# A change to a kernel

A Trainium2 kernel in raw Bass. Each change is traced through the code before it is run; then its result is given, and at the end why.

## The inputs

From the reference program:

~~~python
D_MODEL = 1024
BATCH = 1
SEQ = 1024
DEPTH = 1
GRID_W = 64
CTX_LEN = 256
EPS = 1e-6
RET_HEADS = 4
RET_QK_DIM = 128
RET_V_DIM = 256
RET_QK_WIDTH = RET_HEADS * RET_QK_DIM
RET_V_WIDTH = RET_HEADS * RET_V_DIM
RET_CHUNK = 128
ROPE_BASE = 10000.0
HY_WIDTH = 512
HY_SHORT = 3
HY_POS_DIM = 33
HY_BANDS = (HY_POS_DIM - 1) // 2
HY_FFN = 64
HY_DECAY_TARGET = 1e-2
HY_FAST_PCT = 0.3
HY_SLOW_PCT = 1.5
N_GROUPS = 4
EXPERTS_PER_GROUP = 8
N_EXPERTS = N_GROUPS * EXPERTS_PER_GROUP
TOP_K = 2
EXPERT_HIDDEN = 512
MOE_BLOCK = 128
IN_WIDTH = 2 * RET_QK_WIDTH + 2 * RET_V_WIDTH + 3 * HY_WIDTH + 2 * D_MODEL
IN_SPLITS = (RET_QK_WIDTH, 2 * RET_QK_WIDTH, 2 * RET_QK_WIDTH + RET_V_WIDTH, 2 * RET_QK_WIDTH + 2 * RET_V_WIDTH, 2 * RET_QK_WIDTH + 2 * RET_V_WIDTH + 3 * HY_WIDTH, 2 * RET_QK_WIDTH + 2 * RET_V_WIDTH + 3 * HY_WIDTH + D_MODEL)
MLA_HEADS = 8
QK_NOPE = 64
QK_ROPE = 32
V_DIM = 64
Q_LORA = 384
KV_LORA = 256
Q_BLOCK = 128
MLA_OUT = MLA_HEADS * V_DIM
def setup_inputs(seed=0):
    out = dict(first_inputs(seed))
    for name, value in second_inputs(seed + 1).items():
        if name != "x":
            out[name + "_2"] = value
    return out
def setup_inputs(seed=0):
    import zlib
    import numpy as np
    out = dict(_drawn_inputs(seed))
    spreads = {}
    factors = {'hy_conv_b': 4.084,
     'hy_ffn_b1': 6.079,
     'hy_ffn_freq': 5.954,
     'hy_ffn_b2': 4.314,
     'router_group_b': 4.868,
     'router_expert_b': 4.748,
     'q_norm_g_2': 8.0,
     'kv_norm_g_2': 4.656,
     'k_k_2': 39.064,
     'k_a_2': 3.049,
     'lnx_g_2': 20.345,
     'lnx_b_2': 44.181,
     'gate_b_2': 6.03,
     'router_group_b_2': 12.191,
     'router_expert_b_2': 16.449,
     'norm_final_g_2': 7.869,
     'norm_ffn_g_2': 5.235}
    for name, (base, spread) in spreads.items():
        noise = np.random.default_rng([zlib.crc32(name.encode()), seed]).standard_normal(out[name].shape)
        drawn = base * np.exp(spread * noise) if base else spread * noise
        out[name] = jnp.asarray(drawn.astype(out[name].dtype))
    for name, factor in factors.items():
        out[name] = (out[name] * factor).astype(out[name].dtype)
    return out
~~~

## The kernel

This version passes the check below. Parts that the changes do not touch are left out, as marked.

~~~python
import concourse.bass as bass
from concourse import mybir
from contextlib import ExitStack
import numpy as np
F32 = mybir.dt.float32
I32 = mybir.dt.int32
U32 = mybir.dt.uint32
ALU = mybir.AluOpType
ACT = mybir.ActivationFunctionType
AXX = mybir.AxisListType.X
P = 128
D = 1024
KT = D // P
SEQ = 1024
CTX = 256
HALF = 512
EPS = 1e-6
class Named:
# ... lines 19 to 33 stand in the diff
    def sems(self, *names):
        new = [self.nc.alloc_semaphore(name=f"{self.phase}_{n}") for n in names]
        self.own.extend(new)
        return new
    def block(self):
        return self.stack.enter_context(self.nc.Block())
    @staticmethod
    def retire(nc):
        nc.clear_and_free_semaphores(Mem.spent)
        nc.all_engine_barrier()
        Mem.spent = []
# ... lines 45 to 47 left out
VECS = [("norm1_g", 8), ("norm2_g", 8), ("b_in", 52), ("hy_conv_w", 36), ("hy_conv_b", 12), ("hy_skip", 4),
        None,
        ("ada_b", 48), ("c", 8), ("c_ctx", 8), ("q_norm_g_2", 3), ("kv_norm_g_2", 2), ("k_k_2", 4), ("k_a_2", 4),
        ("r_k_2", 4), ("lnx_g_2", 4), ("lnx_b_2", 4), ("gate_b_2", 16), ("norm_mix_g_2", 8), ("norm_ffn_g_2", 8),
# ... lines 52 to 63 left out
def vec(cols, name, n=0):
    return cols[:, PLACES[name][0] + n:PLACES[name][0] + n + 1]
# ... lines 66 to 73 left out
    def _(gp):
        for n, (dst, src) in enumerate(pairs):
            gp.dma_start(dst, src).then_inc(asided, 16)
            if n >= needed - 1:
                gp.wait_ge(asided, 16 * (n + 1))
    return asided
class Chain:
    def __init__(self, eng, sem, i=None, per=0):
        self.eng, self.sem, self.i, self.per, self.n = eng, sem, i, per, 0
    def __call__(self, ins):
        self.n += 1
        ins.then_inc(self.sem, 1)
        self.eng.wait_ge(self.sem, self.n if self.i is None else self.i * self.per + self.n)
# ... lines 87 to 90 left out
def rows_to_tiles(ap):
    return ap.rearrange("l (k p) n -> p (l k) n", p=P)
def experts_to_tiles(ap):
    return ap.rearrange("l e (k p) n -> p (l e) k n", p=P)
def phase_norm(nc, name, X, ntiles, outT, scale, shift, K, src=None, y_dram=None):
    SLOTS = 4
    with Mem(nc, name) as m:
        sq = m.sb("sq", [P, 2, D])
        ys = m.sb("y", [P, SLOTS, D])
        ss = m.sb("ss", [P, ntiles, 4])
        bk = m.banks(8)
        summed, rooted, inv, yok, turned, evac0, evac1 = m.sems("summed", "rooted", "inv", "yok", "turned", "evac0", "evac1")
        xin = m.sems(*[f"xin{t}" for t in range(ntiles)])
        ysaved = m.sems(*[f"ysaved{s}" for s in range(SLOTS)])
        b = m.block()
        tok = lambda t: slice(t * P, (t + 1) * P)
        @b.sync
        def _(sp):
            if src is not None:
                for t in range(ntiles):
                    sp.dma_start(X[:, t, :], src[tok(t), :]).then_inc(xin[t], 16)
            if y_dram is not None:
                for t in range(ntiles):
                    sp.wait_ge(yok, t + 1)
                    sp.dma_start(y_dram[tok(t), :], ys[:, t % SLOTS, :]).then_inc(ysaved[t % SLOTS], 16)
                for s in range(SLOTS):
                    sp.wait_ge(ysaved[s], 16 * (ntiles // SLOTS))
        @b.scalar
        def _(act):
            for t in range(ntiles + 2):
                if t < ntiles:
# ... lines 122 to 125 left out
                    act.activation(sq[:, t % 2, :], X[:, t, :], ACT.Square, accum_out=ss[:, t, 0:1]).then_inc(summed, 1)
                    act.wait_ge(summed, t + 1)
                    act.activation(ss[:, t, 1:2], ss[:, t, 0:1], ACT.Sqrt, scale=1.0 / D, bias=K.eps[:, 0:1]).then_inc(rooted, 1)
# ... lines 129 to 165 left out
def phase_proj_T(nc, name, w, kt, xT, ntiles, unroll, evac, uses_dve=False, ntok=SEQ):
    with Mem(nc, name) as m:
        wt = m.sb("w", [P, unroll, kt, P])
# ... lines 169 to 171 left out
        bk = m.banks(nb)
# ... lines 173 to 178 left out
        def _(sp):
            with sp.Fori(0, steps) as i:
                for s in range(unroll):
                    sp.wait_ge(wfree, i * unroll + (s + 1))
                    sp.dma_start(wt[:, s, :, :], w[:, :, bass.ds(i * (unroll * P) + s * P, P)]).then_inc(wfull[s], 16)
# ... lines 184 to 197 left out
        wait = (lambda e, sem, n: e.wait_ge(sem, n)) if uses_dve else hold
# ... lines 199 to 209 left out
def phase_proj_N(nc, name, w, kt, xT, tok0, ntok_tiles, ngroups, width, evac, uses_dve=False, unroll=2, aside=(), before=()):
    with Mem(nc, name) as m:
        wt = m.sb("w", [P, unroll, kt, width])
        T = ntok_tiles
        nb = min(8, T)
        bk = m.banks(nb)
# ... lines 216 to 221 left out
        def _(sp):
            for dst, src in before:
                sp.dma_start(dst, src).then_inc(came, 16)
            with sp.Fori(0, steps) as i:
                for s in range(unroll):
                    sp.wait_ge(wfree, i * unroll + (s + 1))
                    sp.dma_start(wt[:, s, :, :], w[:, :, bass.ds(i * (unroll * width) + s * width, width)])\
                      .then_inc(wfull[s], 16)
# ... lines 230 to 245 left out
        wait = (lambda e, sem, n: e.wait_ge(sem, n)) if uses_dve else hold
# ... lines 247 to 271 left out
        def _(sp):
            sp.dma_start(z[:, :], flat(I["ret_decay_logit"]).rearrange("(a n) -> a n", a=1).to_broadcast([P, 8])).then_inc(come, 16)
            sp.dma_start(pos[:, :, :], I["k_pos"]).then_inc(come, 16)
            sp.dma_start(cpos[:, :], I["k_cpos"]).then_inc(come, 16)
# ... lines 276 to 306 left out
def phase_ctx(nc, I, K, R, hcT, w_in):
    with Mem(nc, "ctx") as m:
# ... lines 309 to 312 left out
        bk = m.banks(8)
        w0, w1, w2, done, ev, kds, st = m.sems("w0", "w1", "w2", "done", "ev", "kds", "st")
# ... lines 315 to 317 left out
        def _(sp):
            sp.dma_start(w[:, 0, :, :], w_in[:, :, 512:1024]).then_inc(w0, 16)
            sp.dma_start(w[:, 1, :, :], w_in[:, :, 1024:1536]).then_inc(w1, 16)
            sp.dma_start(bias[:, :], I["b_in"][:, 512:2048].to_broadcast([P, 1536])).then_inc(w2, 16)
            sp.dma_start(w[:, 2, :, :], w_in[:, :, 1536:2048]).then_inc(w2, 16)
# ... lines 323 to 358 left out
def phase_qk(nc, I, K, w, xT, qk, bcol):
    with Mem(nc, "qk") as m:
        wt = m.sb("w", [P, 2, KT, P])
# ... lines 362 to 365 left out
        bk = m.banks(8)
# ... lines 367 to 372 left out
        def _(sp):
            sp.dma_start(cs[:, :, :], I["k_rope1"]).then_inc(come, 16)
            sp.dma_start(rot[:, :], I["k_rot1"]).then_inc(come, 16)
            with sp.Fori(0, STEPS) as i:
                for s in range(2):
                    sp.wait_ge(wfree, i * 2 + (s + 1))
                    sp.dma_start(wt[:, s, :, :], w[:, :, bass.ds(i * 256 + s * P, P)]).then_inc(wfull[s], 16)
        @b.gpsimd
        def _(gp):
            gp.memset(sc[:, 0:RH], 1.0).then_inc(scale_ok, 1)
            gp.memset(sc[:, RH:], KSCALE).then_inc(scale_ok, 1)
# ... lines 384 to 404 left out
        def _(act):
            act.sem_inc(evac, 4)
            with act.Fori(0, STEPS) as i:
                for s in range(2):
                    for h in range(2):
                        hold(act, done, i * 4 + (2 * s + h + 1))
                        act.activation(one(qk[:, bass.ds(i * 2 + s, 1), h * HALF:(h + 1) * HALF]), bk[2 * s + h][:, :], ACT.Identity,
                                       bias=K.cols[:, bass.ds(i * 2 + (s + bcol), 1)]).then_inc(evac, 1)
        @b.vector
        def _(dve):
# ... lines 415 to 417 left out
            with dve.Fori(0, STEPS) as i:
                then = Chain(dve, chain, i, 2)
                for s in range(2):
                    q = one(qk[:, bass.ds(i * 2 + s, 1), :])
                    scale = sc[:, bass.ds(i * 2 + s, 1)]
# ... lines 423 to 438 left out
        on = m.sb("on", [P, NCH, RV])
# ... lines 440 to 442 left out
        bk = m.banks(8)
# ... lines 444 to 451 left out
        def _(gp):
            with gp.Fori(0, RH) as h:
                hold(gp, scored, h * 8 + 1)
                gp.tensor_copy(qr[:, 1, :], head(qk, h, 4)).then_inc(taken, 1)
                hold(gp, qdone, h * 2 + 1)
                gp.tensor_copy(qr[:, 0, :], head(qk, h)).then_inc(taken, 1)
# ... lines 458 to 547 left out
C = 512
# ... lines 549 to 556 left out
    NT = SEQ // P
# ... lines 558 to 567 left out
        w1 = m.sb("w1", [33, 64])
        w2 = m.sb("w2", [64, 64])
        w3 = m.sb("w3", [64, 2 * C])
# ... lines 571 to 578 left out
        bk = m.banks(8)
# ... lines 580 to 583 left out
        come, browed, lin, chain, sine, mm, decs, fls, abss, sums = m.sems(
            "come", "browed", "lin", "chain", "sine", "mm", "decs", "fls", "abss", "sums")
# ... lines 586 to 589 left out
        def _(sp):
            sp.dma_start(K.ident[:, :], I["k_eye"]).then_inc(loaded, 16)
            sp.dma_start(adasum[:, :], I["k_adasum"]).then_inc(loaded, 16)
            sp.wait_ge(zeroed, 1)
            for name, n in vectors:
                g, r = divmod(PLACES[name][0], P)
                sp.dma_start(rows[r:r + n, g, :], flat(I[name]).rearrange("(n p) -> n p", p=P)).then_inc(loaded, 16)
# ... lines 597 to 754 left out
def phase_forward_norm(nc, I, K, fl, rn, he, ho, H, src, outT, scale, shift):
    NT, XS, YS, FB = SEQ // P, 3, 3, 6
    with Mem(nc, "fwdnorm") as m:
# ... lines 758 to 760 left out
        ys = m.sb("y", [P, YS, D])
        sq = m.sb("sq", [P, D])
        ss = m.sb("ss", [P, NT, 4])
        bk = m.banks(8)
        fb, nb = bk[0:FB], bk[FB:8]
        full = m.sems("full0", "full1")
        xin = m.sems(*[f"xin{n}" for n in range(XS)])
        evac = m.sems("evac0", "evac1")
        scaled, hes, mm, copied, outs = m.sems("scaled", "hes", "mm", "copied", "outs")
        summed, rooted, inv, yok, turned = m.sems("summed", "rooted", "inv", "yok", "turned")
        b = m.block()
        tok = lambda t: slice(t * P, (t + 1) * P)
# ... lines 773 to 839 left out
        def _(dve):
# ... lines 841 to 846 left out
            def normed(t):
# ... lines 848 to 880 left out
def phase_forward(nc, name, I, cos_in, sin_in, H, prod=None, y=None):
    with Mem(nc, name) as m:
# ... lines 883 to 886 left out
        bk = m.banks(8)
        full = m.sems("full0", "full1")
        mm, free, copied, outs, chain = m.sems("mm", "free", "copied", "outs", "chain")
        b = m.block()
        @b.sync
        def _(sp):
            for kt in range(4):
                if kt >= 2:
                    sp.wait_ge(mm, 4 * (kt - 1))
                sp.dma_start(tab[:, kt % 2, :, :], I["k_fwd"][kt].rearrange("p (a n) -> p a n", n=P)).then_inc(full[kt % 2], 16)
# ... lines 897 to 909 left out
        def _(act):
            for kt in range(4):
                for j in range(2):
                    act.wait_ge(mm, 4 * kt + (2 if j == 0 else 4))
                    if kt:
                        act.wait_ge(outs, kt)
                    act.activation(odd[:, j, :], bk[kt % 2 * 4 + 1 + 2 * j][:, :], ACT.Copy).then_inc(copied, 1)
# ... lines 917 to 944 left out
        bk = m.banks(8)
# ... lines 946 to 948 left out
        def _(dve):
            for c in range(4):
                dve.tensor_tensor(xc[:, 4 + c, :], xc[:, 4 + c, :], xc[:, 8 + c, :], ALU.mult).then_inc(z, 1)
            for n in range(8):
                dve.wait_ge(tr, 4 * n + 4)
                dve.tensor_copy(zn[:, n, :], bk[n][:, :])
        @b.tensor
        def _(pe):
            pe.wait_ge(z, 4)
            for par in range(2):
                for mt in range(4):
                    for c in range(4):
                        src = xc[:, 4 + c, :].rearrange("p (n two) -> p two n", two=2)[:, par, mt * P:(mt + 1) * P]
                        pe.transpose(bk[par * 4 + mt][:, c * P:(c + 1) * P], src, K.ident[:, :]).then_inc(tr, 1)
def phase_inverse(nc, I, K, prod, xc, hyT):
    with Mem(nc, "inv") as m:
        tab = m.sb("tab", [P, 2, 8, C])
        t = m.sb("t", [P, 2, C])
        bk = m.banks(8)
        full = m.sems("full0", "full1")
        mm, tdone = m.sems("mm", "tdone")
        b = m.block()
        @b.sync
        def _(sp):
            for par in range(2):
                sp.dma_start(tab[:, par, :, :], I["k_inv"][par].rearrange("p (a n) -> p a n", n=C)).then_inc(full[par], 16)
        @b.tensor
        def _(pe):
            for par in range(2):
                pe.wait_ge(full[par], 16)
# ... lines 979 to 997 left out
MAXB = 54
BT = 96
NTH = SEQ // BT + 1
def phase_merge(nc, name, parts, K, mixedT, gate_w, gate_col, aside, needed, crossed=False):
    (wa, ka, aT), (wb, kb, bT) = parts
    wg, hT = gate_w
    nk = 2 * KT + ka + kb
    with Mem(nc, name) as m:
# ... lines 1006 to 1008 left out
        bk = m.banks(8)
        full = m.sems("full0", "full1")
        wfree, mm, sig, prod, summed = m.sems("wfree", "mm", "sig", "prod", "summed")
        b = m.block()
        asided = copy_aside(m, b, aside, needed)
        turn = (2, 0, 1, 3)
# ... lines 1015 to 1017 left out
        def _(sp):
            with sp.Fori(0, 4) as i:
                for s in range(2):
                    sp.wait_ge(wfree, i * 2 + (s + 1))
                    for k0, n, src, off in srcs:
                        sp.dma_start(w[:, s, k0:k0 + n, :], src[:, :, bass.ds(i * 256 + (s * P + off), P)]).then_inc(full[s], 16)
                    for c in (0, 64) if crossed else ():
                        sp.dma_start(w[c:c + 64, s, nk:nk + ka, :], wa[64 - c:128 - c, :, bass.ds(i * 256 + s * P, P)]).then_inc(full[s], 16)
        @b.tensor
        def _(pe):
            pe.sem_inc(wfree, 2)
            with pe.Fori(0, 4) as i:
                for s in range(2):
                    pe.wait_ge(full[s], i * (64 + 32 * crossed) + (64 + 32 * crossed))
# ... lines 1032 to 1045 left out
        def _(act):
            act.sem_inc(sig, 4)
            with act.Fori(0, 4) as i:
                for s in range(2):
                    for h in range(2):
                        act.wait_ge(summed, i * 4 + (2 * s + h + 1))
                        for j in range(2):
                            hold(act, mm, i * 16 + (8 * s + 4 * h + nth[j] + 1))
                            act.activation(sg[:, h, j, :], bk[4 * h + j][:, :], ACT.Sigmoid,
                                           bias=K.cols[:, bass.ds(i * 2 + (s + gate_col + 8 * j), 1)]).then_inc(sig, 1)
        @b.vector
        def _(dve):
            dve.sem_inc(prod, 4)
            dve.sem_inc(summed, 2)
            with dve.Fori(0, 4) as i:
                for s in range(2):
                    for h in range(2):
                        for j in range(2):
                            dve.wait_ge(mm, i * 16 + (8 * s + 4 * h + nth[2 + j] + 1))
                            dve.wait_ge(sig, i * 8 + (4 * s + 2 * h + j + 5))
                            dve.tensor_tensor(pr[:, h, j, :], bk[4 * h + 2 + j][:, :], sg[:, h, j, :], ALU.mult).then_inc(prod, 1)
# ... lines 1067 to 1111 stand in the diff
        sq = m.sb("sq", [P, 2, D])
        ys = m.sb("y", [P, SLOTS, D])
        ss = m.sb("ss", [P, NT, 4])
        uT = m.sb("uT", [P, 2, KT, P])
        rw = m.sb("rw", [P, KT, NR])
# ... lines 1117 to 1128 left out
        df = m.sb("df", [P, NJ, 1]); far = m.sb("far", [P, NJ, 1])
        blk = m.sb("blk", [P, NJ, 1])
        wide_u = uT[:, :, :, :].rearrange("p s k n -> p (s k n)")
        reach, told = (wide_u[:, h * 1024:h * 1024 + NJ * (MAXB + 1)].rearrange("p (j n) -> p j n", j=NJ) for h in range(2))
# ... lines 1133 to 1139 stand in the diff
        ysaved = m.sems(*[f"ysaved{s}" for s in range(SLOTS)])
        b = m.block()
# ... lines 1142 to 1147 stand in the diff
            sp.dma_start(rb[:, 0:NG], rgb.to_broadcast([P, NG])).then_inc(come, 16)
            sp.dma_start(rb[:, NG:], reb.to_broadcast([P, NE])).then_inc(come, 16)
            sp.dma_start(rc[:, :, :], I["k_iotas"]).then_inc(come, 16)
            sp.dma_start(upper[:, :], I["k_upper"]).then_inc(come, 16)
            for t in range(NT):
                sp.wait_ge(yok, t + 1)
                sp.dma_start(y_dram[tok(t), :], ys[:, t % SLOTS, :]).then_inc(ysaved[t % SLOTS], 16)
            sp.wait_ge(chosen, 1)
            e = sp.value_load(T.be[0:1, 0:1], min_val=0, max_val=NE - 1)
            for j, wj in enumerate((w1, w3)):
                sp.dma_start(T.wu[:, 0, j, :, :], wj[:, bass.ds(e, 1), :, :].rearrange("p a k n -> p (a k) n")).then_inc(T.wufull[0], 16)
            sp.dma_start(T.wd[:, 0, :, :], w2[:, bass.ds(e, 1), :, :].rearrange("p a k n -> p (a k) n")).then_inc(T.wdfull[0], 16)
        @b.gpsimd
        def _(gp):
# ... lines 1162 to 1165 left out
            for s in range(SLOTS):
                gp.wait_ge(ysaved[s], 16 * (NT // SLOTS))
            gp.wait_ge(idxed, 1)
            gp.indirect_dma_start(T.xg[:, 0, :], None, y_dram, bass.IndirectOffsetOnAxis(T.idx[:, 0:1], 0)).then_inc(T.xfull[0], 16)
        @b.tensor
        def _(pe):
            def logits(u):
                if u == 0:
                    pe.wait_ge(come, 16 * 6)
                pe.wait_ge(evac0, u + 1)
                pe.wait_ge(evac1, u + 1)
                for k in range(KT):
# ... lines 1178 to 1194 stand in the diff
            pe.matmul(tb[1][:, 0:NT * NE], K.ones[:, :], flatA, start=True, stop=True).then_inc(before_, 1)
            pe.matmul(tb[0][:, 0:NT * NE], upper[:, :], flatA, start=True, stop=True).then_inc(before_, 1)
            pe.wait_ge(block_of, 1)
            pe.transpose(tb[2][0:1, 0:P], bef[:, :], K.ident[:, :]).then_inc(blocks_row, 1)
            pe.wait_ge(placed, 1)
            for n in range(NJ):
                last = pe.matmul(nb_[0:BT, 0:MAXB + 1], place[:, n, :], told[:, n, :], start=(n == 0), stop=(n == NJ - 1))
# ... lines 1202 to 1221 stand in the diff
            act.activation(b4[:, :, :], a4[:, :, :], ACT.Exp).then_inc(ex, 1)
            act.wait_ge(cnt, 1)
# ... lines 1224 to 1247 stand in the diff
            bc = lambda ap, n: ap.to_broadcast([P, NT, n])
            row = lambda ap, n: ap.rearrange("p (a n) -> p a n", a=1).to_broadcast([P, NT, n])
            L = lb[:, 0:NT * NR].rearrange("p (t n) -> p t n", t=NT)
            then(dve.tensor_tensor(LG[:, :, :], L[:, :, 0:NG], row(rb[:, 0:NG], NG), ALU.add))
# ... lines 1252 to 1300 left out
            dve.tensor_copy(T.be[:, :], tb[2][0:1, 0:MAXB]).then_inc(chosen, 1)
# ... lines 1302 to 1305 left out
            wide = lambda ap, n: ap.to_broadcast([P, NJ, n])
# ... lines 1307 to 1313 left out
            dve.tensor_tensor(place[:, :, :], line(rc[:, 2, :], BT), wide(far[:, :, :], BT), ALU.is_equal).then_inc(placed, 1)
# ... lines 1315 to 1322 left out
            dve.tensor_tensor(T.idx[:, 0:MAXB], nb_[0:BT, 0:MAXB], upto[:, 1:MAXB + 1], ALU.subtract).then_inc(idxed, 1)
def phase_experts(nc, name, K, hidden, w1, w3, w2, scale, shift, T, y_dram, out_dram, gate=None):
    HT = hidden // P
    with Mem(nc, name) as m:
        wu, wd, idx, xg = T.wu, T.wd, T.idx, T.xg
        now = m.sb("now", [BT, 2], I32)
        uT = m.sb("uT", [P, 2, KT, BT])
        si = m.sb("si", [P, HT * BT])
        hT = m.sb("hT", [P, HT * BT])
        yo = m.sb("yo", [BT, 2, D])
        bk = m.banks(8)
# ... lines 1334 to 1336 left out
        wufree, wdfree, xt, ux, up, sil, gated, ymm, yout = m.sems(
# ... lines 1338 to 1341 left out
        def _(sp):
            def load(s, e, free):
                sp.wait_ge(wufree, free)
                for j, wj in enumerate((w1, w3)):
                    sp.dma_start(wu[:, s, j, :, :], wj[:, bass.ds(e, 1), :, :].rearrange("p a k n -> p (a k) n")).then_inc(wufull[s], 16)
# ... lines 1347 to 1356 left out
        def _(gp):
            n = gp.value_load(T.nb[0:1, 0:1], **pairs)
            with gp.Fori(0, n) as i:
                for s in range(2):
                    hold(gp, xt, i * 2 + (s + 2))
                    gp.tensor_copy(now[:, 1 - s:2 - s], idx[:, bass.ds(i * 2 + (s + 1), 1)]).then_inc(picked, 1)
                    hold(gp, picked, i * 2 + (s + 1))
                    gp.indirect_dma_start(xg[:, 1 - s, :], None, y_dram, bass.IndirectOffsetOnAxis(now[:, 1 - s:2 - s], 0)).then_inc(xfull[1 - s], 16)
        @b.tensor
        def _(pe):
# ... lines 1367 to 1371 left out
            def turn(slot):
                for k in range(KT):
                    last = pe.transpose(bk[k // 4][:, k % 4 * BT:(k % 4 + 1) * BT], xg[:, slot, k * P:(k + 1) * P], K.ident[0:BT, 0:BT])
                last.then_inc(xt, 1)
# ... lines 1376 to 1450 left out
def phase_combine(nc, name, K, X, T, out_dram, gain, out):
    NT = SEQ // P
    G = 4
    with Mem(nc, name) as m:
# ... lines 1455 to 1458 left out
        full = m.sems(*[f"full{s}" for s in range(G)])
        chain, come, added, squared, rooted, inv, normed, saved = m.sems(
# ... lines 1461 to 1463 left out
        def _(gp):
            for t in range(NT):
                if t >= G:
                    gp.wait_ge(added, t - G + 1)
                for j in range(2):
                    gp.indirect_dma_start(g[:, t % G, j, :], None, out_dram, bass.IndirectOffsetOnAxis(T.dest[:, j, t:t + 1], 0)).then_inc(full[t % G], 16)
        @b.sync
        def _(sp):
            sp.dma_start(gr[:, :], gain.rearrange("(a n) -> a n", a=1).to_broadcast([P, D])).then_inc(come, 16)
            for t in range(NT):
                sp.wait_ge(normed, t + 1)
                sp.dma_start(out[t * P:(t + 1) * P, :], X[:, t, :]).then_inc(saved, 16)
            sp.wait_ge(saved, 16 * NT)
# ... lines 1477 to 1504 left out
CH = 64
# ... lines 1506 to 1508 left out
def phase_taps(nc, name, w, xT, zc, ntiles, unroll, tap, bias=None, aside=()):
    with Mem(nc, name) as m:
        wt = m.sb("w", [P, unroll, KT, P])
        up = m.sb("up", [P, unroll, SEQ + 2])
        nb = 2 * unroll
        bk = m.banks(nb)
# ... lines 1515 to 1520 left out
        def _(sp):
            with sp.Fori(0, steps) as i:
                for s in range(unroll):
                    sp.wait_ge(wfree, i * unroll + (s + 1))
                    sp.dma_start(wt[:, s, :, :], w[:, :, bass.ds(i * (unroll * P) + s * P, P)]).then_inc(wfull[s], 16)
        @b.gpsimd
        def _(gp):
            for s in range(unroll):
                for n in (0, SEQ + 1):
                    gp.memset(up[:, s, n:n + 1], 0.0).then_inc(zero, 1)
            for n, (dst, src) in enumerate(aside):
                gp.dma_start(dst, src).then_inc(asided, 16)
                gp.wait_ge(asided, 16 * (n + 1))
# ... lines 1534 to 1578 left out
        def _(sp):
            for dst, src in ((W.tri[:, :, :, :], I["k_tri"]), (W.level[:, :, :, :], I["k_level"]),
                             (W.headones[:, :], I["k_headones"]), (W.carry[:, :], I["k_carry"]), (W.eye64[:, :], I["k_eye64"]),
                             (W.wup[:, :], I["w_up_2"].rearrange("l d r c -> (l d r) c")),
                             (W.aup[:, :], I["a_up_2"].rearrange("l d r c -> (l d r) c")), (W.gup[:, :], I["g_up_2"][0])) + aside:
                sp.dma_start(dst, src).then_inc(come, 16)
            sp.wait_ge(come, 16 * (8 + len(aside)))
# ... lines 1586 to 1599 left out
        def _(act):
            act.activation(Z[:, 12, :], Z[:, 12, :], ACT.Tanh)
            act.activation(Z[:, 14, :], Z[:, 14, :], ACT.Sigmoid)
# ... lines 1603 to 1606 left out
        bk = m.banks(8)
        (mm, scaled, squared, sg, root, inv, floored, normed, summed, shifted, kmade, bmade, ksum, decay, scaled_up, bonus) = m.sems(
            "mm", "scaled", "squared", "sg", "root", "inv", "floored", "normed", "summed", "shifted", "kmade", "bmade", "ksum",
            "decay", "scaled_up", "bonus")
# ... lines 1611 to 1712 left out
def phase_rwkv_chunks(nc, K, W, Z, p, pr, elc, Y):
    with Mem(nc, f"rc{p}") as m:
# ... lines 1715 to 1725 left out
        S = sb2("S", [CH])
        bk8 = m.banks(8)
        bk = [bk8[0:4], bk8[4:8]]
# ... lines 1729 to 1739 left out
        def tok(src, it, d, j):
            c = (chunk0(it, d) + j) * CH
            return src[..., c:c + CH]
# ... lines 1743 to 1923 left out
        bk = m.banks(4)
        chain, rooted, mm = m.sems("chain", "rooted", "mm")
# ... lines 1926 to 1948 left out
        def _(act):
            act.wait_ge(chain, 6)
            act.activation(st[:, 3, :, :], st[:, 2, :, :], ACT.Sqrt, scale=1.0 / CH, bias=W.lnx_eps[:, 0:1]).then_inc(rooted, 1)
# ... lines 1952 to 1966 left out
def phase_mla_norm(nc, name, K, zm, cT):
    NT = SEQ // P
    parts = ((0, QL, 0, 3, "q_norm_g_2"), (QL, KVL, 3, 2, "kv_norm_g_2"))
    with Mem(nc, name) as m:
        sq = m.sb("sq", [P, 2, LQ])
        ss = m.sb("ss", [P, 3, 2, NT])
        bk = m.banks(4)
        squared, rooted, inv, normed, turned, evac = m.sems("squared", "rooted", "inv", "normed", "turned", "evac")
# ... lines 1975 to 1995 left out
        def _(dve):
            dve.wait_ge(rooted, 2)
            dve.reciprocal(ss[:, 2, :, :], ss[:, 1, :, :]).then_inc(inv, 1)
            dve.wait_ge(inv, 1)
            for t in range(NT):
                for j, (c0, n, _, _, _) in enumerate(parts):
                    last = dve.tensor_scalar(zm[:, t, c0:c0 + n], zm[:, t, c0:c0 + n], ss[:, 2, j, t:t + 1], None, ALU.mult)
                last.then_inc(normed, 1)
# ... lines 2004 to 2016 left out
        bk = m.banks(8)
        wcome, vcome, mm, turned, folded, vmm, ev = m.sems("wcome", "vcome", "mm", "turned", "folded", "vmm", "ev")
# ... lines 2019 to 2061 left out
        def _(act):
            for h in range(2):
                act.wait_ge(folded, h + 1)
                for slot in range(4):
                    r = slice(64, 128) if slot % 2 == 0 else slice(0, 64)
                    act.activation(KTs[r, slot, h * HALF:(h + 1) * HALF], bk[2 + h][r, :], ACT.Copy, scale=MSCALE)
def phase_mla_heads(nc, name, K, w_uq, w_ukv, cT, rope, KTs, V, oT):
    NQ = SEQ // P
    with Mem(nc, name) as m:
# ... lines 2071 to 2073 left out
        mx = m.sb("mx", [P, 2]); sm = m.sb("sm", [P, 2]); rs = m.sb("rs", [P, 2])
        sc = [m.stack.enter_context(nc.psum_tensor(f"{name}_sc{n}", [P, SEQ], F32)) for n in range(2)]
        bk = m.banks(4)
        tb, ob, pj = bk[0:2], bk[2], bk[3]
        wqcome = m.sems("wqcome0", "wqcome1"); wkcome = m.sems("wkcome0", "wkcome1")
        pjmm, pjout, sdone, mxed, exped, inv, normed, tdone, pt0, pt1, odone, oout = m.sems(
# ... lines 2080 to 2108 left out
        def _(pe):
# ... lines 2110 to 2132 left out
            def turn(g):
                pe.wait_ge(normed, g + 1)
                for x in range(2):
                    pe.wait_ge((pt0, pt1)[x], g)
                    for k in range(4):
                        last = pe.transpose(tb[x][:, k * P:(k + 1) * P], pb[:, g % 2, (4 * x + k) * P:(4 * x + k + 1) * P], K.ident[:, :])
                    last.then_inc(tdone, 1)
# ... lines 2140 to 2198 left out
        def _(dve):
# ... lines 2200 to 2207 left out
            def norm(g):
# ... lines 2209 to 2211 left out
                dve.tensor_scalar(pb[:, g % 2, :], pb[:, g % 2, :], rs[:, g % 2:g % 2 + 1], None, ALU.mult).then_inc(normed, 1)
            def out(h):
                dve.wait_ge(odone, h + 1)
                c = 64 * (h % 2)
                dve.tensor_copy(oT[c:c + 64, h // 2, 0:HALF], ob[c:c + 64, :]).then_inc(oout, 1)
# ... lines 2217 to 2219 left out
            for g in range(LAST):
# ... lines 2221 to 2227 left out
                dve.tensor_copy(PT[h % 2][:, 0:4, u * P:(u + 1) * P], tb[0][:, :].rearrange("p (k n) -> p k n", k=4)).then_inc(pt0, 1)
# ... lines 2229 to 2250 left out
        def _(sp):
            for dst, src in pairs:
                sp.dma_start(dst, src).then_inc(moved, 16)
            sp.wait_ge(moved, 16 * len(pairs))
# ... lines 2255 to 2258 left out
        def _(gp):
            gp.memset(t, 0.0)
def retention_branch(nc, I, K, S, w_in, hT, spare):
    with Mem(nc, "ret") as m:
        R = Named()
# ... lines 2264 to 2286 left out
def hyena(nc, I, K, S, w_in, hT, hyT):
    with Mem(nc, "hy") as m:
        H = m.sb("H", [P, 4, 4, C])
        with Mem(nc, "hyf") as mf:
            rn = mf.sb("rn", [P, 2 * C])
            wide = lambda ap: ap.rearrange("p a (b n) -> p (a b) n", b=2)
            phase_front(nc, I, K, K.X, rn, (wide(hT[:, 0:4, :]), wide(hT[:, 4:8, :]), wide(hyT[:, :, :])))
            he, ho = mf.sb("he", [P, 8, C]), mf.sb("ho", [P, 8, C])
            phase_forward_norm(nc, I, K, K.X, rn, he, ho, H, I["x"][0], hT, lambda k: K.mod[:, 0, 0, k:k + 1], lambda k: K.mod[:, 0, 1, k:k + 1])
# ... lines 2296 to 2298 left out
        prod = K.X[:, :, :].rearrange("p (a b) (c n) -> p a (b c) n", b=2, n=C)
        col = lambda base: (lambda t: K.cols[:, bass.ds(t + base, 1)])
        cw, cb, b0 = PLACES["hy_conv_w"][0], PLACES["hy_conv_b"][0], PLACES["b_in"][0] + 24
        taps = [col(cw), col(cw + 12), col(cw + 24), col(cb)]
        rows = S.rows.rearrange("(b p) d -> p b d", p=BT)
        clear = tuple((rows[:, n:n + 2, :], nil[0:BT].rearrange("p (a d) -> p a d", a=1).to_broadcast([BT, 2, D])) for n in range(0, MAXB, 2))
        phase_taps(nc, "hin", w_in[:, :, 3072:4608], hT, xc, 12, 2, lambda j, t: taps[j](t), bias=col(b0),
                   aside=tiles_of(S.hT, hT) + clear)
        zn = xc[:, 8:12, :].rearrange("p a (b c) -> p (a b) c", c=C)
# ... lines 2308 to 2314 stand in the diff
        T.dest = m.sb("dest", [P, 2, 8], U32)
        T.wt = m.sb("wt", [P, 2, 8])
        ws = tuple(experts_to_tiles(I[w]) for w in (w1, w3, w2))
        with Mem(nc, f"ex{tag}") as mx:
            T.be = mx.sb("be", [1, MAXB], I32)
# ... lines 2320 to 2329 stand in the diff
    with Mem(nc, "b1") as m:
        K.mod, K.gt, K.X = m.sb("mod", [P, 3, 2, 8]), m.sb("gt", [P, 2, D]), m.sb("X", [P, KT, D])
        w_in = rows_to_tiles(I["w_in"])
        with Mem(nc, "mix") as mm:
            hyT = mm.sb("hyT", [P, 4, SEQ]); hT = mm.sb("hT", [P, KT, SEQ])
# ... lines 2335 to 2349 stand in the diff
        W.tri = m.sb("tri", [P, 2, 2, CH])
        W.level = m.sb("level", [P, 2, 6, CH])
        W.headones = m.sb("headones", [P, P])
        W.carry = m.sb("carry", [P, SEQ])
# ... lines 2354 to 2362 left out
        with Mem(nc, "rwkvh") as mh:
            hT = mh.sb("hT", [P, KT, SEQ])
            phase_rwkv_consts(nc, I, K, W, aside=((hT[:, :, :], S.hT),))
            col = lambda base: (lambda t: K.cols[:, bass.ds(t + base, 1)])
# ... lines 2367 to 2374 left out
def second(nc, I, K, S, out):
    with Mem(nc, "b2") as m:
        K.X = m.sb("X", [P, KT, D])
        w_in = rows_to_tiles(I["w_in_2"])
        with Mem(nc, "b2z") as mz:
            oT = mz.sb("oT", [P, 4, SEQ])
            with Mem(nc, "b2h") as mh:
                hT = mh.sb("hT", [P, KT, SEQ])
                phase_norm(nc, "norm2", K.X, 8, hT, lambda k: vec(K.cols, "norm_mix_g_2", k), None, K, src=S.x)
                mla(nc, I, K, S, w_in, hT, oT)
            Mem.retire(nc)
            Z = mz.sb("Z", [P, 15, SEQ])
            rwkv(nc, I, K, S, w_in, Z, K.X[:, :, :].rearrange("p (a b) n -> p a b n", a=2))
            Mem.retire(nc)
            mixedT = Z[:, 4:12, :]
            with Mem(nc, "b2m") as mh:
                hT = mh.sb("hT", [P, KT, SEQ])
# ... lines 2392 to 2401 stand in the diff
        K = Named()
        K.ident = m.sb("ident", [P, P])
        K.ones = m.sb("ones", [P, P])
        K.eps = m.sb("eps", [P, 1])
        K.cols = m.sb("cols", [P, VGROUPS * P])
        S = Named()
        S.hT = nc.dram_tensor("keep_hT", [P, KT, SEQ], F32, kind="Internal").ap()
        S.hyT = nc.dram_tensor("keep_hyT", [P, 4, SEQ], F32, kind="Internal").ap()
        S.x = nc.dram_tensor("keep_x", [SEQ, D], F32, kind="Internal").ap()
        S.normed = nc.dram_tensor("keep_normed", [SEQ, D], F32, kind="Internal").ap()
        S.rows = nc.dram_tensor("keep_rows", [MAXB * BT, D], F32, kind="Internal").ap()
        first(nc, I, K, S)
        Mem.retire(nc)
        second(nc, I, K, S, out)
# ... lines 2416 to 2440 left out
def hyena_constants():
# ... lines 2442 to 2446 left out
    phase = (f(2.0 * np.pi) * t[:, None] * bands[None, :]).astype(f)
# ... lines 2448 to 2457 left out
    for a, T in enumerate(order):
# ... lines 2459 to 2534 left out
    arrays, I = {}, {}
# ... lines 2536 to 2538 left out
        I[name] = nc.dram_tensor(f"in_{name}", a.shape, mybir.dt.from_np(a.dtype), kind="ExternalInput").ap()
# ... lines 2540 to 2543 left out
~~~

## The check

Each version is built for the chip and then run in the instruction-level simulator with its race detector on. The run must end, and the outputs must be finite and agree with the reference within bounds. A version can fail by a data race, a semaphore race, a deadlock, NaN or inf, wrong values, a read of memory that it has not written, or a refusal by the build. The simulator fills memory that was never written with NaN and refuses most reads of bytes that still belong to an earlier tile. The race detector takes semaphore waits and drains, with what follows from them, as order. Queue order serves between TensorE's matmuls and transposes, except in the row-tile case below; on another engine it does not order a compute instruction's write after an earlier compute instruction's read, whatever the distance. It also counts as data races, when nothing orders them, two engines on one PSUM bank and 32-partition quadrant, reads included; two matmuls from different row tiles of one tiling mode into one bank and quadrant; and two Pool instructions in which different Q7 cores both read or both write the same 16 partitions, the cores being counted from each operand's start partition. A wait on an engine's compute instruction covers its earlier compute instructions. Most reads of SBUF or PSUM bytes last written under another tensor's name are refused, padding included.

## Change 1, to the kernel above

~~~diff
--- before.py
+++ after.py
@@ -19,15 +19,15 @@
     pass
 class Mem:
     spent = []
-    def __init__(self, nc, phase):
-        self.nc, self.phase, self.stack, self.own = nc, phase, ExitStack(), []
+    def __init__(self, nc, phase, side=None):
+        self.nc, self.phase, self.side, self.stack, self.own = nc, phase, side, ExitStack(), []
     def __enter__(self):
         return self
     def __exit__(self, *exc):
         Mem.spent.extend(self.own)
         return self.stack.__exit__(*exc)
     def sb(self, name, shape, dt=F32):
-        return self.stack.enter_context(self.nc.sbuf_tensor(f"{self.phase}_{name}", shape, dt))
+        return self.stack.enter_context(self.nc.sbuf_tensor(f"{self.phase}_{name}", shape, dt, side=self.side))
     def banks(self, count):
         return [self.stack.enter_context(self.nc.psum_tensor(f"{self.phase}_bank{n}", [P, HALF], F32))
                 for n in range(count)]
@@ -1067,45 +1067,10 @@
                         dve.wait_ge(prod, i * 8 + (4 * s + 2 * h + 6))
                         dve.tensor_tensor(mixedT[:, bass.ds(i * 2 + s, 1), h * HALF:(h + 1) * HALF].rearrange("p a n -> p (a n)"),
                                           pr[:, h, 0, :], pr[:, h, 1, :], ALU.add).then_inc(summed, 1)
-def phase_residual(nc, name, w, xT, X, gate=None):
-    with Mem(nc, name) as m:
-        wt = m.sb("w", [P, 2, KT, HALF])
-        t = m.sb("t", [P, 2, HALF])
-        bk = m.banks(8)
-        full = m.sems("full0", "full1")
-        mm, gated, added = m.sems("mm", "gated", "added")
-        b = m.block()
-        @b.sync
-        def _(sp):
-            for g in range(2):
-                sp.dma_start(wt[:, g, :, :], w[:, :, g * HALF:(g + 1) * HALF]).then_inc(full[g], 16)
-        @b.tensor
-        def _(pe):
-            for g in range(2):
-                pe.wait_ge(full[g], 16)
-                for n in range(8):
-                    if g:
-                        pe.wait_ge(added, n + 1)
-                    for k in range(KT):
-                        last = pe.matmul(bk[n][:, :], xT[:, k, n * P:(n + 1) * P], wt[:, g, k, :], start=(k == 0), stop=(k == KT - 1))
-                    last.then_inc(mm, 1)
-        @b.vector
-        def _(dve):
-            for g in range(2):
-                gg = slice(g * HALF, (g + 1) * HALF)
-                for n in range(8):
-                    dve.wait_ge(mm, 8 * g + n + 1)
-                    if gate is None:
-                        dve.tensor_tensor(X[:, n, gg], X[:, n, gg], bk[n][:, :], ALU.add).then_inc(added, 1)
-                        continue
-                    c = 8 * g + n
-                    if c >= 2:
-                        dve.wait_ge(added, c - 1)
-                    dve.tensor_tensor(t[:, c % 2, :], bk[n][:, :], gate[:, gg], ALU.mult).then_inc(gated, 1)
-                    dve.wait_ge(gated, c + 1)
-                    dve.tensor_tensor(X[:, n, gg], X[:, n, gg], t[:, c % 2, :], ALU.add).then_inc(added, 1)
-def phase_moe_front(nc, name, I, K, X, scale, shift, rgw, rgb, rew, reb, T, y_dram, w1, w3, w2):
-    NT, SLOTS, TB = SEQ // P, 4, 3
+def phase_mix_route(nc, name, I, K, X, w, wt, xT, mix_gate, scale, shift, rgw, rgb, rew, reb, T, y_dram, w1, w3, w2):
+    NT, SLOTS = SEQ // P, 4
+    MIXED = ((0, 0), (1, 0), (0, 1), (1, 1)) + tuple((t, h) for t in range(2, NT) for h in range(2))
+    mixed_at = lambda t, h: MIXED.index((t, h)) + 1
     NR = NG + NE
     NJ = 2 * NT
     with Mem(nc, name) as m:
@@ -1133,7 +1098,11 @@
         place = sq[:, :, :].rearrange("p s n -> p (s n)")[:, 0:NJ * BT].rearrange("p (j n) -> p j n", j=NJ)
         upto = m.sb("upto", [BT, MAXB + 1])
         bk = m.banks(8)
-        tb, lb, nb_ = bk[0:6], bk[6], bk[7]
+        tb, lb, nb_, mb = (bk[0], bk[1], bk[4]), bk[2], bk[3], bk[4:8]
+        gt = m.sb("gt", [P, 2, HALF])
+        halves = [slice(h * HALF, (h + 1) * HALF) for h in range(2)]
+        wcame = m.sems("wcame0", "wcame1")
+        mixed, taken, added = m.sems("mixed", "taken", "added")
         summed, rooted, inv, yok, turned, evac0, evac1 = m.sems("summed", "rooted", "inv", "yok", "turned", "evac0", "evac1")
         come, logit, chain, ex, cnt, before_, block_of, blocks_row, chosen, fixed, placed, listed, idxed = m.sems(
             "come", "logit", "chain", "ex", "cnt", "before", "blockof", "blocksrow", "chosen", "fixed", "placed", "listed", "idxed")
@@ -1142,6 +1111,9 @@
         tok = lambda t: slice(t * P, (t + 1) * P)
         @b.sync
         def _(sp):
+            for h in range(2):
+                for k in range(0, KT, 2):
+                    sp.dma_start(wt[k // 2][:, :, halves[h]], w[:, k:k + 2, halves[h]]).then_inc(wcame[h], 16)
             rk = lambda ap: ap.rearrange("l (k p) n -> p (l k) n", p=P)
             sp.dma_start(rw[:, :, 0:NG], rk(rgw)).then_inc(come, 16)
             sp.dma_start(rw[:, :, NG:], rk(rew)).then_inc(come, 16)
@@ -1178,17 +1150,32 @@
                     for c in (0, 64):
                         last = pe.matmul(lb[c:c + 64, u * NR:(u + 1) * NR], uT[:, u % 2, k, c:c + 64], rw[:, k, :], start=(k == 0), stop=(k == KT - 1))
                 last.then_inc(logit, 1)
-            for t in range(NT):
+            def mix(t, h):
+                if t >= 2:
+                    pe.wait_ge(taken, 2 * (t - 2) + h + 1)
+                for k in range(KT):
+                    if t == 0 and k % 2 == 0:
+                        pe.wait_ge(wcame[h], 16 * (k // 2 + 1))
+                    last = pe.matmul(mb[2 * (t % 2) + h][:, :], xT[:, k, tok(t)], wt[k // 2][:, k % 2, halves[h]], start=(k == 0), stop=(k == KT - 1))
+                last.then_inc(mixed, 1)
+            def turn(t):
                 pe.wait_ge(yok, t + 1)
                 for h in range(2):
-                    if t >= TB:
-                        pe.wait_ge((evac0, evac1)[h], t - TB + 1)
+                    if t:
+                        pe.wait_ge((evac0, evac1)[h], t)
                     for q in range(4):
-                        last = pe.transpose(tb[2 * (t % TB) + h][:, q * P:(q + 1) * P],
-                                            ys[:, t % SLOTS, (4 * h + q) * P:(4 * h + q + 1) * P], K.ident[:, :])
+                        last = pe.transpose(tb[h][:, q * P:(q + 1) * P], ys[:, t % SLOTS, (4 * h + q) * P:(4 * h + q + 1) * P], K.ident[:, :])
                     last.then_inc(turned, 1)
-                if t >= 1:
-                    logits(t - 1)
+            for t, h in MIXED[0:4]:
+                mix(t, h)
+            turn(0)
+            for t in range(2, NT):
+                for h in range(2):
+                    mix(t, h)
+                turn(t - 1)
+                logits(t - 2)
+            turn(NT - 1)
+            logits(NT - 2)
             logits(NT - 1)
             pe.wait_ge(cnt, 1)
             flatA = A[:, :, :].rearrange("p e t -> p (e t)")
@@ -1202,20 +1189,22 @@
             last.then_inc(listed, 1)
         @b.scalar
         def _(act):
-            for t in range(NT + 2):
-                if t < NT:
+            for i in range(1, NT + 2):
+                if i - 1 < NT:
+                    t = i - 1
+                    act.wait_ge(added, 2 * t + 2)
                     if t >= 2:
                         act.wait_ge(summed, t - 1)
                     act.activation(sq[:, t % 2, :], X[:, t, :], ACT.Square, accum_out=ss[:, t, 0:1]).then_inc(summed, 1)
                     act.wait_ge(summed, t + 1)
                     act.activation(ss[:, t, 1:2], ss[:, t, 0:1], ACT.Sqrt, scale=1.0 / D, bias=K.eps[:, 0:1]).then_inc(rooted, 1)
-                if t >= 2:
-                    u = t - 2
+                if i >= 2:
+                    u = i - 2
                     act.wait_ge(turned, 2 * u + 1)
                     if u >= 2:
                         act.wait_ge(logit, u - 1)
                     for k in range(4):
-                        last = act.activation(uT[:, u % 2, k, :], tb[2 * (u % TB)][:, k * P:(k + 1) * P], ACT.Identity, scale=scale(k),
+                        last = act.activation(uT[:, u % 2, k, :], tb[0][:, k * P:(k + 1) * P], ACT.Identity, scale=scale(k),
                                               bias=shift(k) if shift else 0.0)
                     last.then_inc(evac0, 1)
             act.wait_ge(chain, 4)
@@ -1224,24 +1213,40 @@
             act.activation(e2[:, :, :], d2[:, :, :], ACT.Exp).then_inc(ex, 1)
         @b.vector
         def _(dve):
-            for t in range(NT + 1):
-                if t < NT:
+            for i in range(NT + 2):
+                if 0 <= i - 1 < NT:
+                    t = i - 1
                     dve.wait_ge(rooted, t + 1)
                     dve.reciprocal(ss[:, t, 2:3], ss[:, t, 1:2]).then_inc(inv, 1)
                     dve.wait_ge(inv, t + 1)
+                    dve.wait_ge(added, 2 * t + 2)
                     if t >= SLOTS:
                         dve.wait_ge(turned, 2 * (t - SLOTS) + 2)
                         dve.wait_ge(ysaved[t % SLOTS], 16 * (t // SLOTS))
                     dve.tensor_scalar(ys[:, t % SLOTS, :], X[:, t, :], ss[:, t, 2:3], None, ALU.mult).then_inc(yok, 1)
-                if t >= 1:
-                    u = t - 1
+                if i >= 2:
+                    u = i - 2
                     dve.wait_ge(turned, 2 * u + 2)
                     if u >= 2:
                         dve.wait_ge(logit, u - 1)
                     for k in range(4, 8):
-                        last = dve.tensor_scalar(uT[:, u % 2, k, :], tb[2 * (u % TB) + 1][:, (k - 4) * P:(k - 3) * P], scale(k),
+                        last = dve.tensor_scalar(uT[:, u % 2, k, :], tb[1][:, (k - 4) * P:(k - 3) * P], scale(k),
                                                  shift(k) if shift else None, ALU.mult, *([ALU.add] if shift else []))
                     last.then_inc(evac1, 1)
+                if i < NT:
+                    for h in range(2):
+                        n = 2 * i + h
+                        dve.wait_ge(mixed, mixed_at(i, h))
+                        if mix_gate is None:
+                            dve.tensor_tensor(X[:, i, halves[h]], X[:, i, halves[h]], mb[2 * (i % 2) + h][:, :], ALU.add).then_inc(added, 1)
+                            dve.wait_ge(added, n + 1)
+                            dve.sem_inc(taken, 1)
+                            continue
+                        if i:
+                            dve.wait_ge(added, n - 1)
+                        dve.tensor_tensor(gt[:, h, :], mb[2 * (i % 2) + h][:, :], mix_gate[:, halves[h]], ALU.mult).then_inc(taken, 1)
+                        dve.wait_ge(taken, n + 1)
+                        dve.tensor_tensor(X[:, i, halves[h]], X[:, i, halves[h]], gt[:, h, :], ALU.add).then_inc(added, 1)
             then = Chain(dve, chain)
             dve.wait_ge(logit, NT)
             dve.wait_ge(come, 16 * 6)
@@ -2308,7 +2313,7 @@
         phase_hyena_turn(nc, K, xc, zn)
         phase_forward(nc, "fwdz", I, zn, zn, H, prod, hyT[:, :, 0:C])
         phase_inverse(nc, I, K, prod, xc, hyT)
-def moe(nc, tag, I, K, S, hidden, scale, shift, names, gate, gain, out):
+def moe(nc, tag, I, K, S, w_out, mixedT, spare, mix_gate, hidden, scale, shift, names, gate, gain, out):
     rgw, rgb, rew, reb, w1, w3, w2 = names
     with Mem(nc, f"moe{tag}") as m:
         T = Named()
@@ -2320,10 +2325,12 @@
             T.nb = mx.sb("nb", [1, 2], I32)
             T.idx = mx.sb("idx", [BT, MAXB + 1], I32)
             T.wu = mx.sb("wu", [P, 2, 2, KT, hidden])
-            T.wd = mx.sb("wd", [P, 2, hidden // P, D])
+            T.wd = mixedT.rearrange("p (s a) n -> p s a n", s=2)[:, :, 0:hidden // P, :]
+            whole = T.wu[:, 1, :, :, :].rearrange("p j k n -> p (j k n)").rearrange("p (k n) -> p k n", n=D) if spare is None else None
+            wide = spare or tuple(whole[:, k:k + 2, :] for k in range(0, KT, 2))
             T.xg = mx.sb("xg", [BT, 2, D])
             T.wufull = mx.sems("wufull0", "wufull1"); T.wdfull = mx.sems("wdfull0", "wdfull1"); T.xfull = mx.sems("xfull0", "xfull1")
-            phase_moe_front(nc, f"mfront{tag}", I, K, K.X, scale, shift, I[rgw], I[rgb], I[rew], I[reb], T, S.normed, *ws)
+            phase_mix_route(nc, f"route{tag}", I, K, K.X, w_out, wide, mixedT, mix_gate, scale, shift, I[rgw], I[rgb], I[rew], I[reb], T, S.normed, *ws)
             phase_experts(nc, f"experts{tag}", K, hidden, *ws, scale, shift, T, S.normed, S.rows, gate)
         phase_combine(nc, f"combine{tag}", K, K.X, T, S.rows, gain, out)
 def first(nc, I, K, S):
@@ -2335,15 +2342,17 @@
             hyena(nc, I, K, S, w_in, hT, hyT)
             Mem.retire(nc)
             retention_branch(nc, I, K, S, w_in, hT, hyT[:, :, :])
-            retT, h2T, mixedT = hT, mm.sb("h2T", [P, KT, SEQ]), mm.sb("mixedT", [P, KT, SEQ])
+            retT, h2T = hT, mm.sb("h2T", [P, KT, SEQ])
+            mw = Mem(nc, "mixed", side="right")
+            mixedT = mw.sb("T", [P, KT, SEQ])
             phase_merge(nc, "merge1", ((rows_to_tiles(I["ret_w_o"]), 8, retT), (rows_to_tiles(I["hy_w_o"]), 4, hyT)), K, mixedT,
                         (w_in[:, :, 4608:], h2T), PLACES["b_in"][0] + 36,
                         tiles_of(h2T, S.hT) + ((hyT[:, :, :], S.hyT),) + tiles_of(K.X, I["x"][0].rearrange("(t p) d -> p t d", p=P)), 5)
-            phase_residual(nc, "resid1", rows_to_tiles(I["w_out"]), mixedT, K.X, K.gt[:, 0, :])
         Mem.retire(nc)
-        moe(nc, 1, I, K, S, 512, lambda k: K.mod[:, 2, 0, k:k + 1], lambda k: K.mod[:, 2, 1, k:k + 1],
+        moe(nc, 1, I, K, S, rows_to_tiles(I["w_out"]), mixedT, None, K.gt[:, 0, :], 512, lambda k: K.mod[:, 2, 0, k:k + 1], lambda k: K.mod[:, 2, 1, k:k + 1],
             ("router_group_w", "router_group_b", "router_expert_w", "router_expert_b", "expert_w1", "expert_w3", "expert_w2"), K.gt[:, 1, :],
             I["final_norm_g"], S.x)
+        mw.__exit__(None, None, None)
 def rwkv(nc, I, K, S, w_in, Z, pr):
     with Mem(nc, "rwkv") as m:
         W = Named()
@@ -2392,10 +2401,10 @@
                 phase_merge(nc, "merge2", ((rows_to_tiles(I["w_br_mla_2"]), 4, oT), (rows_to_tiles(I["w_br_rwkv_2"]), 4, Z)), K, mixedT,
                             (w_in[:, :, 2592:], hT), PLACES["gate_b_2"][0],
                             tiles_of(hT, S.hT) + tiles_of(K.X, S.x.rearrange("(t p) d -> p t d", p=P)), 4, crossed=True)
-            phase_residual(nc, "resid2", rows_to_tiles(I["w_out_2"]), mixedT, K.X)
-        moe(nc, 2, I, K, S, 256, lambda k: vec(K.cols, "norm_ffn_g_2", k), None,
-            ("router_group_w_2", "router_group_b_2", "router_expert_w_2", "router_expert_b_2", "w1_2", "w3_2", "w2_2"), None,
-            I["norm_final_g_2"], out)
+            Mem.retire(nc)
+            moe(nc, 2, I, K, S, rows_to_tiles(I["w_out_2"]), mixedT, tuple(t[:, k:k + 2, :] for t in (oT, Z) for k in (0, 2)), None, 256, lambda k: vec(K.cols, "norm_ffn_g_2", k), None,
+                ("router_group_w_2", "router_group_b_2", "router_expert_w_2", "router_expert_b_2", "w1_2", "w3_2", "w2_2"), None,
+                I["norm_final_g_2"], out)
 def two_blocks(nc, I, out):
     Mem.spent = []
     with Mem(nc, "all") as m:
~~~

### Trace

1. Hunks, in order.
- `Mem` gains `side`, passed to `sbuf_tensor`.
- `phase_residual` goes. `phase_mix_route` takes `w, wt, xT, mix_gate` and builds `MIXED` and `mixed_at`.
- Banks: `tb` is bk[0], bk[1], bk[4]; `lb` bk[2]; `nb_` bk[3]; `mb` bk[4:8]. New: `gt` (4 KiB per partition), `wcame[0..1]`, `mixed`, `taken`, `added`.
- SP: eight weight DMAs, four on each `wcame[h]`, before the `come` loads.
- PE: `mix`, `turn`, `logits` in a new interleave.
- ACT: loop shifted by one, waits on `added`.
- DVE: norm, evacuation, residual add per trip.
- `moe`: `T.wd` becomes a view of `mixedT`; the weights go into `T.wu` slot 1 or `spare`.
- `first`: `mixedT` in `mw`, side right. `second`: `moe` moves inside `b2z`, with a retire before it.

2. Weight view shapes. For block 1 `T.wu` is [P,2,2,8,512]; slot 1 holds 2*8*512 = 8192 elements, viewed as 8 by 1024, cut into four [P,2,1024] pieces. For block 2, `oT` and `Z` at k = 0 and 2 give four [P,2,1024] pieces; `mixedT` is `Z[:, 4:12, :]`, so they do not overlap it. Each DMA writes `wt[k // 2][:, :, halves[h]]`, [P,2,512], from `w[:, k:k + 2, halves[h]]`. Shapes agree, and the bytes are written and read under one name.

3. Do the `wcame` waits protect those reads? SP runs:
`for h in range(2): for k in range(0, KT, 2): sp.dma_start(...).then_inc(wcame[h], 16)`
with no wait between. So for h = 0 the DMAs for k = 0, 2, 4, 6 are all in flight on `wcame[0]`, which ends at 64. PE at t = 0 runs `pe.wait_ge(wcame[h], 16 * (k // 2 + 1))`: 16 before k = 0, 32 before k = 2, 48 before k = 4, 64 before k = 6.

Which increments meet 16? The Trainium skill's DMA page says a DMA's 16 comes as separate +1 writes from up to 16 engines that finish independently. It warns that two in-flight DMAs sharing one semaphore can satisfy a threshold before the earlier one has landed. Eight engines done with DMA 0 and eight done with both would already exceed 16 while eight of DMA 0's shares are missing. It also says completion is not FIFO per issuing engine, so SP's issue order does not rescue the wait. Only 64, the total, is unambiguous.

The matmul at k = 0 then reads `wt[0]` with nothing proving that DMA 0 landed. This is a wait that different increments can meet.

4. Is there some other order that closes step 3? PE's first instructions in the phase are `mix(0, 0)`, then `mix(1, 0)`. Before k = 0 the sole wait is on `wcame[0]`; `if t >= 2` skips `taken`. No other engine waits on `wcame`. Nothing closes it. By contrast `copy_aside` waits after each DMA from `needed - 1` on, so its thresholds are totals of what has been issued, and the `come` wait is for all `16 * 6`. The partial thresholds here differ in kind.

5. Mixed counts. `MIXED` starts (0,0),(1,0),(0,1),(1,1), so `mixed_at` gives 1, 3 for tile 0; 2, 4 for tile 1; 5, 6 for tile 2; 15, 16 for tile 7. PE issues in that order. DVE trip 0 waits 1 and 3, trip 1 waits 2 and 4. Counts agree.

6. Can the engines lock up? PE: four mixes, `turn(0)`, `mix(2,*)`, `turn(1)`, `logits(0)`, and so on.
- `turn(0)` needs yok 1: DVE trip 1, needing rooted 1, needing ACT after added 2, from DVE trip 0. Available.
- `mix(2,0)` and `mix(2,1)` need taken 1 and 2, from trip 0.
- DVE trip 2 makes yok 2, drains u = 0 on turned 2, then adds tile 2 on mixed 5 and 6. `turn(1)` needs yok 2 and evac 1, both there.
- Middle, DVE trip 5: t = 4 needs rooted 5 from added 10 (trip 4), turned 2, and `ysaved[0]` 16. u = 3 needs turned 8 and logit 2; PE gives `logits(1)` right after `turn(2)`, and `turn(3)` after `mix(4)`, which needs taken 5 and 6 from trip 2.
- Last, trip 9: u = 7 needs turned 16 and logit 6; PE does `turn(7)` after `logits(5)`, with evac 7 from trip 8.
No cycle appears.

7. Transpose banks are single now. `turn(t)` waits evac0 and evac1 at t, so both readers have drained tile t-1 before the overwrite. `mb` banks: `mix(t,h)` reuses bank 2*(t%2)+h after `taken` 2*(t-2)+h+1, the increment on that bank's reading multiply. In the ungated path DVE waits `added` n+1 before `sem_inc(taken, 1)`, so the read is complete there too.

8. `tb[2]` is now bk[4]. Its transpose follows `pe.wait_ge(block_of, 1)`, well after DVE's last read of bk[4] at tile 6; DVE had reached tile 7 and the chain before that, and `logits(7)` needs evac1 8. Closed by order through DVE.

9. `gt` and X. At n >= 2, DVE waits `added` n-1, so add n-2 has finished reading `gt[:, h]`. The multiply is awaited by `taken` n+1 before the add. ACT's Square and DVE's norm multiply read X[:, t] only after `added` 2t+2.

10. `T.wd` over `mixedT`. The early load into `T.wd[:, 0]` waits `chosen`, which DVE raises after PE's block-row transpose, behind every mix. No overlap with the `mix` reads. The load into `T.wu[:, 0]` does not touch slot 1.

11. Legality and space. `mixedT.rearrange` is applied to a tensor object in block 1; the API notes show `rearrange` on a tensor. Block 1 drops a separate `wd` and the old residual buffers, so growth is small. Block 2 keeps `oT` (16 KiB), `Z` (60) and X (32), plus `wu` 32 and `xg` 8, plus about 45 KiB of printed route buffers: roughly 193 KiB, under 208. The left-out buffers stop an exact sum.

12. Weighing. Buffers, banks and the interleave hold up. The remaining fault is `pe.wait_ge(wcame[h], 16 * (k // 2 + 1))` against four unordered DMAs on one semaphore. It depends on no particular data and sits at the first matmul of the phase. Its consequence could also be named a data race on `wt[0]`, but the ambiguity of the wait comes first. The forecast is a semaphore race on `wcame`.

Verdict before the run: it fails with a semaphore race (chance of passing: 13 in 100).

### Result

The version failed with a semaphore race.

~~~text
SemaphoreRace: PE (I-4368) waits for semaphore $106 route1_wcame0 >= 16, which can be met by SP (I-4304) (incremented it to 16) and also by SP (I-4307) (incremented it to 64): on hardware the wait may pass after either.
~~~

## Trying a fix

Step 3 found this. PE (I-4368) is the wait for 16 on `wcame[0]`, met by SP I-4304 (16) or I-4307 (64), the first and last of its four weight DMAs. Each DMA needs its own semaphore, keeping the piecewise start; a total wait would lose it.

~~~diff
--- before.py
+++ after.py
@@ -1102,5 +1102,5 @@
         gt = m.sb("gt", [P, 2, HALF])
         halves = [slice(h * HALF, (h + 1) * HALF) for h in range(2)]
-        wcame = m.sems("wcame0", "wcame1")
+        wcame = m.sems(*[f"wcame{n}" for n in range(KT)])
         mixed, taken, added = m.sems("mixed", "taken", "added")
         summed, rooted, inv, yok, turned, evac0, evac1 = m.sems("summed", "rooted", "inv", "yok", "turned", "evac0", "evac1")
@@ -1114,5 +1114,5 @@
             for h in range(2):
                 for k in range(0, KT, 2):
-                    sp.dma_start(wt[k // 2][:, :, halves[h]], w[:, k:k + 2, halves[h]]).then_inc(wcame[h], 16)
+                    sp.dma_start(wt[k // 2][:, :, halves[h]], w[:, k:k + 2, halves[h]]).then_inc(wcame[4 * h + k // 2], 16)
             rk = lambda ap: ap.rearrange("l (k p) n -> p (l k) n", p=P)
             sp.dma_start(rw[:, :, 0:NG], rk(rgw)).then_inc(come, 16)
@@ -1156,5 +1156,5 @@
                 for k in range(KT):
                     if t == 0 and k % 2 == 0:
-                        pe.wait_ge(wcame[h], 16 * (k // 2 + 1))
+                        pe.wait_ge(wcame[4 * h + k // 2], 16)
                     last = pe.matmul(mb[2 * (t % 2) + h][:, :], xT[:, k, tok(t)], wt[k // 2][:, k % 2, halves[h]], start=(k == 0), stop=(k == KT - 1))
                 last.then_inc(mixed, 1)
~~~

Indices `4 * h + k // 2` run from 0 to 7, each raised once to 16 and awaited at tile 0 before its piece is read, so no wait can be met by another DMA. Tile 1 follows in PE order. The cost is six more semaphores per route phase. The stop came early in block 1's route, so a later race on `X`, `T.wd` or a bank could still be hidden; the printed waits show none. Chance of passing: 84 in 100.

The patched version passed the check.

The run confirms that one semaphore per weight DMA cures the fault: 16 is now each semaphore's total, and no second fault showed in simulation, though the patched version was not run on a chip. It adds no extra order and keeps the start of `mix` after the first piece, at the price of six more semaphores. The indices on the SP and PE lines work only together, so neither hunk is proven alone.

## Why change 1 failed

By the Trainium skill's DMA page, with DMAs in flight together on one semaphore, a threshold below their total does not show that the earlier one landed. The removed `phase_residual` put one DMA on each `full[g]` and waited for 16. A chip could be harmed too: that page records stale partitions in such a case. This kernel was not run on one.

The trace in hindsight. Step 3 decided it, and step 4 confirmed that PE has no other wait on those weights.

Step 3's example is false: "Eight engines done with DMA 0 and eight done with both" gives 8 + 16 = 24 with none of DMA 0's shares missing. Eight done with both and eight with neither gives 16, with eight missing.

Step 11's "about 45 KiB of printed route buffers" is false: the printed ones sum to about 37.7 KiB, taking `NR` as 36, so the step's "roughly 193 KiB" should be about 186. That step also rested on left-out buffers. The patched version keeps the same buffers and views, so its build settles space and the `mixedT.rearrange` doubt; its run settles the lock-up doubt. The data race on `wt[0]` that step 12 names beside the semaphore race is not in the message.

To carry over. When a change splits one load into several DMAs so that compute can start early, check that every increment that a wait does not count is ordered after that wait, or after the increments that it does count. Where neither holds, one semaphore per DMA, a wait for the total, or a wait by the issuer between the DMAs removes the race; of these, the first keeps both the early start and the loads in flight together.
